# A change to a kernel

A Trainium2 kernel in raw Bass. Each change is traced through the code before it is run; then its result is given, and at the end why.

## The inputs

From the reference program:

~~~python
D_MODEL = 1024
BATCH = 1
SEQ = 128
DEPTH = 2
DEC_BATCH = 1
DEC_SEQ = 256
PAST_LEN = 128
GRID_W = 64
N_MIXERS = 2
N_HYENA_LAYERS = (DEPTH + 1) // 2
N_ATTN_LAYERS = DEPTH // 2
SHORT_CONV = 3
FILTER_HIDDEN = 64
N_BANDS = 16
POS_EMB_DIM = 1 + 2 * N_BANDS
DECAY_TARGET = 1e-2
FAST_DECAY_PCT = 0.3
SLOW_DECAY_PCT = 1.5
N_HEADS = 16
HEAD_DIM = D_MODEL // N_HEADS
WIN_ROWS = 8
WIN_COLS = 16
Q_BLOCK = 128
N_GROUPS = 4
EXPERTS_PER_GROUP = 4
N_EXPERTS = N_GROUPS * EXPERTS_PER_GROUP
TOP_K = 2
D_EXPERT = 512
DEEPNORM_ALPHA = (2 * DEPTH) ** 0.25
DEEPNORM_BETA = (8 * DEPTH) ** -0.25
LN_EPS = 1e-5
kernel_name = 'hybrid_hyena_natten_hmoe_diffusion_step'
~~~

The reference program's inputs, by name, type and shape:

~~~text
x_prompt: float32 [1, 128, 1024]
x_sample: float32 [1, 256, 1024]
cache_k: float32 [1, 1, 16, 128, 64]
cache_v: float32 [1, 1, 16, 128, 64]
c: float32 [1, 1024]
c_ctx: float32 [1024]
w_ada: float32 [2, 1024, 6144]
b_ada: float32 [2, 6144]
ln_g: float32 [2, 2, 1024]
ln_b: float32 [2, 2, 1024]
hy_w_in: float32 [1, 1024, 3072]
hy_b_in: float32 [1, 3072]
hy_conv_w: float32 [1, 3, 3072]
hy_conv_b: float32 [1, 3072]
hy_f_w1: float32 [1, 33, 64]
hy_f_b1: float32 [1, 64]
hy_f_w2: float32 [1, 64, 64]
hy_f_b2: float32 [1, 64]
hy_f_w3: float32 [1, 64, 2048]
hy_f_freq: float32 [1, 64]
hy_decay: float32 [1, 2048]
hy_d: float32 [1, 1024]
hy_w_out: float32 [1, 1024, 1024]
hy_b_out: float32 [1, 1024]
na_w_qkv: float32 [1, 1024, 3072]
na_b_qkv: float32 [1, 3072]
na_rpb: float32 [1, 16, 15, 31]
na_w_out: float32 [1, 1024, 1024]
na_b_out: float32 [1, 1024]
moe_w_group: float32 [2, 1024, 4]
moe_b_group: float32 [2, 4]
moe_w_expert: float32 [2, 1024, 16]
moe_b_expert: float32 [2, 16]
moe_w_up: float32 [2, 16, 1024, 1024]
moe_w_down: float32 [2, 16, 512, 1024]
~~~

## The kernel

This version passes the check below. Parts that the changes do not touch are left out, as marked.

~~~python
import math
from contextlib import ExitStack
import numpy as np
import concourse.bass as bass
from concourse import mybir
D = 1024
KT = D // 128
PROMPT, SAMPLE = 128, 256
TOK = PROMPT + SAMPLE
TT = TOK // 128
COND = [0, 1, 1]
DEPTH = 2
HEADS, DH = 16, 64
PAST = 128
GRID_W, ROWS, WIN_ROWS, WIN_COLS = 64, SAMPLE // 64, 8, 16
RPB_C = 2 * WIN_COLS - 1
RPB_H = (2 * WIN_ROWS - 1) * RPB_C
# ... lines 18 to 24 stand in the diff
ALPHA = (2 * DEPTH) ** 0.25
LN_EPS = 1e-5
PAD = TOK + 3
SEQ_AT = [(0, PROMPT, 1), (PROMPT, TOK, PROMPT + 2)]
# ... lines 29 to 57 stand in the diff
    return min(2 * n + 2, 2 * count - 1)
V_ADA, V_CC, V_CS, V_BQK = 0, 96, 104, 112
V_BIN, V_CW, V_CB = 128, 152, 224
# ... lines 61 to 67 stand in the diff
        a = np.outer(np.arange(L), w)
        return np.cos(a), np.sin(a)
# ... lines 70 to 72 left out
    cp, sp = tables(PROMPT)
    dft = np.concatenate([tiles(cs), tiles(ss), tiles(cs.T / SAMPLE), tiles(ss.T / SAMPLE),
# ... lines 75 to 92 left out
    moe = np.zeros((128, MC_COLS), np.float32)
    moe[:, MC_TRI:MC_TRI + 128] = np.triu(np.ones((128, 128)), 1)
    moe[:, MC_ONES:MC_ONES + 128] = 1.0
# ... lines 96 to 101 stand in the diff
    f32, i32 = mybir.dt.float32, mybir.dt.int32
    ACT = mybir.ActivationFunctionType
    ALU = mybir.AluOpType
    AX = mybir.AxisListType.X
    ctx = ExitStack()
    with ctx:
        origin = (nc.sbuf_base + 31) // 32 * 32
        def at(name, shape, offset, dt=f32):
            return nc.alloc_sbuf_tensor_at(name, shape, dt, offset=origin + offset)
        RA = RING * 16384
        RX0 = RA + 12288 + 12384
        RTOK = RX0 + 12384
        RK = RTOK + 12288
        RM = RK + 24576
        RS = RM + 15872
# ... lines 117 to 124 left out
        mh1 = at("mh1", [FH, TOK], RA + 4608)
        fw1 = at("fw1", [FEAT, FH], RA + 6144)
        fw2 = at("fw2", [FH, FH], RA + 6400)
# ... lines 128 to 134 stand in the diff
        V1 = at("V1", [128, 128], RX0 + 9728)
        V2 = at("V2", [128, 128], RX0 + 10240)
        qT = at("qT", [128, KT, TOK], RX0)
        oT = at("oT", [128, KT, TOK], RX0)
        mc = at("mc", [128, MC_COLS], RX0)
        tok = at("tok", [128, TT, D], RTOK)
# ... lines 141 to 151 left out
        dft = at("dft", [128, DFT_COLS], RM)
        tmp = at("tmp", [128, 2, 512], RM + 10240)
# ... lines 154 to 168 left out
        ex = at("ex", [128, 15], RM + 1472)
# ... lines 170 to 172 left out
        R = at("R", [128, 64], RM + 2112)
        t48 = at("t48", [128, TT, 16], RM + 2560)
        nbase = at("nbase", [128, 33], RM + 2752)
# ... lines 176 to 194 stand in the diff
        ident = at("ident", [128, 128], o); o += 512
        VT = at("VT", [128, 248], o); o += 992
        mod = [at(f"mod{l}", [128, 48, 2], o + 384 * l) for l in range(2)]; o += 768
        scond = at("scond", [128, KT, 32], o); o += 1024
        cond_sum = at("cond_sum", [128, 2], o); o += 32
# ... lines 200 to 205 left out
        nmax = at("nmax", [128, 48], RK + 14016)
        den = at("den", [128, 48], o); o += 192
# ... lines 208 to 214 stand in the diff
        expert_done = [sem(f"expert_done{l}") for l in range(DEPTH)]
        group_ready = sem("group_ready")
        evacuated = [sem(f"evacuated{b}") for b in range(8)]
        first_in, x_in, filt_in, rows_in, moe_in, att_in, dft_in = (
            sem(n) for n in ("first_in", "x_in", "filt_in", "rows_in", "moe_in", "att_in", "dft_in"))
        scond_ready, mod_ready, cond_cols = sem("scond_ready"), sem("mod_ready"), sem("cond_cols")
        cond_sum_ready = sem("cond_sum_ready")
        marg_ready, mh_ready, decay_ready, taps_ready = (
# ... lines 223 to 247 stand in the diff
            eng.wait_ge(w_loaded[i % RING], 16 * (i // RING + 1))
        def wait_group(eng, g):
# ... lines 250 to 252 left out
        def wait_all_evacuated(eng, end):
            for g in range(end - 8, end):
                wait_evacuated(eng, g)
        @block.sync
        def _(sp):
            def last_group(j):
                for l in range(DEPTH):
                    for seg, first, count in ADA_SEG[l]:
                        for n in range(count):
                            if ada_piece(l, first + n) == j:
# ... lines 263 to 274 stand in the diff
                    return
                for l in range(DEPTH):
                    m = W_AT[f"moe{l}"]
                    if m <= j < m + MOE_W:
                        sp.wait_ge(expert_done[l], (j - m) // 3 + 1)
                        return
                sp.wait_ge(group_ready, last_group(j) + 1)
            def load(i, src, k):
                wait_slot_free(i)
                sp.dma_start(w_view(i, k, 4096 // k), src.rearrange("(k p) n -> p k n", p=128)
                             ).then_inc(w_loaded[i % RING], 16)
            def experts(l):
                up, down = A["moe_w_up"][l], A["moe_w_down"][l]
                first = W_AT[f"moe{l}"]
# ... lines 289 to 298 left out
                with sp.Fori(1, EXPERTS // 2) as p:
                    for half in range(2):
                        expert(2 * p + half, first + 3 * half,
                               lambda c, half=half: sp.wait_ge(expert_done[l], 2 * p + half - 1) if c == 0 else None)
            for s in range(ADA_W):
                if s == 1:
# ... lines 305 to 320 stand in the diff
                load(W_AT["out1"] + s, A["na_w_out"][0][:, s * 512:(s + 1) * 512], 8)
            experts(1)
            for t in range(TT):
                sp.wait_ge(ln_done, 3 * TT + t + 1)
# ... lines 325 to 328 left out
        def _(pool):
# ... lines 330 to 337 left out
                pool.dma_start(fcol[:, i:i + 1], A[n].rearrange("a (p o) -> p (a o)", o=1)).then_inc(filt_in, 16)
            row_to_all(dabs[:], A["hy_decay"], 2 * D).then_inc(filt_in, 16)
# ... lines 340 to 351 stand in the diff
                row_to_all(rows[:, 1, :], A["ln_g"][l, which], D).then_inc(rows_in, 16)
                row_to_all(rows[:, 2, :], A["ln_b"][l, which], D).then_inc(rows_in, 16)
            def moe_side(l):
                S = moe_sems[l]
                pool.wait_ge(ln_done, TT * (2 * l + 1))
                pool.dma_start(wr[:, :, 0:4], A["moe_w_group"][l].rearrange("(k p) n -> p k n", p=128)).then_inc(moe_in, 16)
                pool.dma_start(wr[:, :, 4:20], A["moe_w_expert"][l].rearrange("(k p) n -> p k n", p=128)).then_inc(moe_in, 16)
                row_to_all(br[:, 0:4], A["moe_b_group"][l], 4).then_inc(moe_in, 16)
# ... lines 360 to 382 stand in the diff
            pool.wait_ge(ln_done, TT * 2)
            for i in range(2):
                src = A["na_rpb_rev"]
                first = RPB_H - (WIN_ROWS - 3) * RPB_C - WIN_COLS - (RPB_WIN - 1) + i * RPB_C
# ... lines 387 to 409 left out
        def _(pe):
            def bank(g):
                if g >= 8:
                    wait_evacuated(pe, g - 8)
                return ps[g % 8]
            def mm(out, lhsT, rhs, first=True, last=True):
                return nc.tensor.matmul(out, lhsT, rhs, start=first, stop=last)
            def ada(l, seg):
                name, first, count = ADA_SEG[l][seg]
                for n in range(count + 1):
                    if n < count:
                        i = ada_piece(l, first + n)
                        out = bank(G_AT[name] + ada_row(n))
                        wait_weights(pe, i)
                        w = w_view(i, 8, 512)
                        for k in range(KT):
                            q = slice(32 * (k % 4), 32 * (k % 4) + 32)
                            last = mm(out[q, :], scond[:, k, :], w[:, k, :], k < 4, k >= 4)
                        last.then_inc(group_ready, 1)
                    if n >= 1:
                        out = bank(G_AT[name] + ada_col(n - 1, count))
# ... lines 431 to 437 stand in the diff
                    for h in range(2):
# ... lines 439 to 498 left out
            pe.wait_ge(taps_ready, 1)
            spectrum("filtK", hsum, hdif)
            pe.wait_ge(mod_ready, 1)
# ... lines 502 to 517 stand in the diff
            spectrum("dft", tok, tok)
# ... lines 519 to 531 left out
            def project_out(l, src):
                for t in range(TT):
                    for h in range(OUT_W):
# ... lines 535 to 538 left out
                        for k in range(KT):
                            last = mm(out[:, :], src[:, k, t * 128:(t + 1) * 128], w[:, k, :], k == 0, k == KT - 1)
# ... lines 541 to 548 stand in the diff
                wait_all_evacuated(pe, G_AT[f"logit{l}"])
                pe.wait_ge(moe_in, 80 * (l + 1))
                out = bank(G_AT[f"logit{l}"])
                for t in range(TT):
# ... lines 553 to 560 stand in the diff
                for t in range(TT):
                    for u in range(t):
                        mm(out[:, 16 * t:16 * t + 16], ones, Msel[:, u, :], u == 0, False)
                    mm(out[:, 16 * t:16 * t + 16], tri, Msel[:, t, :], t == 0, True)
                for u in range(TT):
# ... lines 566 to 621 stand in the diff
            transpose_tiles("xm1", x, KT)
            wait_all_evacuated(pe, G_AT["qk"])
# ... lines 624 to 673 left out
            def weigh(u):
# ... lines 675 to 680 left out
                hs = slice(h * DH, (h + 1) * DH)
# ... lines 682 to 701 left out
        def _(act):
# ... lines 703 to 713 left out
            nc.scalar.activation(scond[:, :, 0:2].rearrange("p k c -> p c k"),
                                 VT[:, V_CC:V_CC + 16].rearrange("p (c k) -> p c k", c=2), ACT.Silu).then_inc(scond_ready, 1)
            def ada(l, seg, from_=0, to=ADA_W + 1):
                name, first, count = ADA_SEG[l][seg]
                for n in range(from_, min(to, count + 1)):
# ... lines 719 to 725 stand in the diff
                        f = 4 * (first + n - 1)
                        wait_group(act, g)
                        nc.scalar.activation(mod[l][:, f:f + 4, :].rearrange("p f c -> p (f c)"), ps[g % 8][:, 0:8],
                                             ACT.Copy).then_inc(evacuated[g % 8], 1)
# ... lines 730 to 754 left out
            act.wait_ge(mod_ready, 1)
# ... lines 756 to 762 stand in the diff
                for a, b, at_ in SEQ_AT:
# ... lines 764 to 769 stand in the diff
                g = G_AT["ut"] + n
# ... lines 771 to 773 left out
            def normalize(n, t):
                act.wait_ge(var_ready, TT * n + t + 1)
                nc.scalar.activation(sd[:, 0, t:t + 1], sd[:, 1, t:t + 1], ACT.Sqrt).then_inc(sd_ready, 1)
                act.wait_ge(mean_ready, TT * n + t + 1)
                nc.scalar.activation(x[:, t, :], x[:, t, :], ACT.Identity, bias=sd[:, 2, t:t + 1], scale=sd[:, 0, t:t + 1]
                                     ).then_inc(norm_done, 1)
            def moe(l):
# ... lines 781 to 791 stand in the diff
                    g = G_AT[f"tok{l}"] + n
# ... lines 793 to 841 stand in the diff
            for j in range(KT):
                g = G_AT["qk"] + KT + j
                wait_group(act, g)
                nc.scalar.activation(kT[:, j, :], ps[g % 8][:, 0:TOK], ACT.Identity,
                                     bias=VT[:, V_BQK + KT + j:V_BQK + KT + j + 1]).then_inc(evacuated[g % 8], 1)
# ... lines 847 to 871 left out
            def flipped(u):
                n = 128 if u < HEADS else 384
                act.wait_ge(t_ready, u + 1)
                if u >= 2:
                    act.wait_ge(pv_done, u - 1)
                nc.scalar.activation(PT[:, u % 2, 0:n], ps[3 + u % 2][:, 0:n], ACT.Copy).then_inc(pt_ready, 1)
# ... lines 878 to 885 left out
        def _(dve):
            v = nc.vector
            steps = [0]
            def link(ins):
                steps[0] += 1
                ins.then_inc(dve_step, 1)
                dve.wait_ge(dve_step, steps[0])
# ... lines 893 to 903 left out
            def ada(l):
                name, _, count = ADA_SEG[l][-1]
                wait_all_evacuated(dve, G_AT[name] + 2 * count)
                link(v.tensor_tensor(mod[l][:], mod[l][:], VT[:, V_ADA + 48 * l:V_ADA + 48 * l + 48].unsqueeze(2
                                     ).to_broadcast([128, 48, 2]), ALU.add))
                link(v.tensor_scalar_add(mod[l][:, 8:16, :], mod[l][:, 8:16, :], 1.0))
                v.tensor_scalar_add(mod[l][:, 32:40, :], mod[l][:, 32:40, :], 1.0).then_inc(mod_ready, 1)
                dve.wait_ge(mod_ready, l + 1)
# ... lines 912 to 929 left out
            for t in range(TT):
                dve.wait_ge(decay_ready, t + 1)
                for h in range(2):
                    hs = slice(h * 512, (h + 1) * 512)
# ... lines 934 to 965 left out
            v.memset(acc[:], 0.0).then_inc(guards_ready, 1)
# ... lines 967 to 973 stand in the diff
                W = PAD - 2
# ... lines 975 to 982 left out
                if part == 2:
                    ins = v.tensor_tensor(uT[:, j, 1:1 + W], uT[:, j, 1:1 + W], a[:, 1:1 + W], ALU.mult)
                    if j == KT - 1:
# ... lines 986 to 992 stand in the diff
                gc = G_AT["dft"] + 2 * n
# ... lines 994 to 1005 left out
            for j in range(KT):
                g = G_AT["inv"] + j
                wait_group(dve, g)
                for a, b, at_ in SEQ_AT:
                    last = v.tensor_tensor(yT[:, j, a:b], ps[g % 8][:, a:b], x0T[:, j, at_:at_ + b - a], ALU.mult)
# ... lines 1011 to 1034 left out
            def residual(l):
# ... lines 1036 to 1038 left out
                def add_projection(t):
                    for h in range(OUT_W):
                        g = G_AT[f"out{l}"] + OUT_W * t + h
                        hs = slice(h * 512, (h + 1) * 512)
# ... lines 1043 to 1055 left out
            def moe(l):
                S = moe_sems[l]
# ... lines 1058 to 1101 left out
                v.tensor_copy(NBi[:], nbase[:]).then_inc(nb_ready, 1)
                dve.wait_ge(nb_ready, l + 1)
                link(v.scalar_tensor_tensor(out=pos[:], in0=nbase[:, 16:32].unsqueeze(1).to_broadcast([128, TT, 16]),
# ... lines 1105 to 1142 stand in the diff
                g = G_AT["qk"] + j
                wait_group(dve, g)
                v.tensor_scalar(qT[:, j, :], ps[g % 8][:, 0:TOK], VT[:, V_BQK + j:V_BQK + j + 1], DH ** -0.5,
                                ALU.add, ALU.mult).then_inc(evacuated[g % 8], 1)
            dve.wait_ge(att_in, 80)
            for n in range(6):
                g = G_AT["v"] + n
                h, t = divmod(n, TT)
                hs = slice(h * 512, (h + 1) * 512)
# ... lines 1152 to 1204 left out
~~~

## The check

Each version is built for the chip and then run in the instruction-level simulator with its race detector on. The run must end, and the outputs must be finite and agree with the reference within bounds. A version can fail by a data race, a semaphore race, a deadlock, NaN or inf, wrong values, a read of memory that it has not written, or a refusal by the build. The simulator fills memory that was never written with NaN and refuses most reads of bytes that still belong to an earlier tile. The race detector takes semaphore waits and drains, with what follows from them, as order. Queue order serves between TensorE's matmuls and transposes, except in the row-tile case below; on another engine it does not order a compute instruction's write after an earlier compute instruction's read, whatever the distance. It also counts as data races, when nothing orders them, two engines on one PSUM bank and 32-partition quadrant, reads included; two matmuls from different row tiles of one tiling mode into one bank and quadrant; and two Pool instructions in which different Q7 cores both read or both write the same 16 partitions, the cores being counted from each operand's start partition. A wait on an engine's compute instruction covers its earlier compute instructions. Most reads of SBUF or PSUM bytes last written under another tensor's name are refused, padding included.

## Change 1, to the kernel above

~~~diff
--- before.py
+++ after.py
@@ -18,7 +18,7 @@
 RPB_WIN = 5 * RPB_C + GRID_W
 EXPERTS, GROUPS, PER_GROUP = 16, 4, 4
 FE = 512
-SLOT_TOK = 64
+SLOT_TOK = 32
 MAX_NB = TOK // SLOT_TOK
 MAX_BLOCKS = 2 * TOK // SLOT_TOK + EXPERTS
 FH, FEAT = 64, 33
@@ -29,29 +29,28 @@
 TILE_AT = [1, PROMPT + 2, PROMPT + 2 + 128]
 NEG = -1.0e30
 RING = 6
-ADA_EARLY = 6
 ADA_W, IN_W, OUT_W, QKV_W = 12, 6, 2, 6
 MOE_W = 3 * EXPERTS
 W_AT, W_N = {}, {}
 _at = 0
-for _name, _n in [("ada0", ADA_W), ("in", IN_W), ("out0", OUT_W), ("ada1", ADA_EARLY), ("moe0", MOE_W),
-                  ("ada1late", ADA_W - ADA_EARLY), ("qkv", QKV_W), ("out1", OUT_W), ("moe1", MOE_W)]:
+for _name, _n in [("ada0", ADA_W)] + [p for s in range(IN_W) for p in ((f"in_{s}", 1), (f"ada1_{s}", 2))] + [
+                  ("out0", OUT_W), ("moe0", MOE_W), ("qkv", QKV_W), ("out1", OUT_W), ("moe1", MOE_W)]:
     W_AT[_name], W_N[_name] = _at, _n
     _at += _n
 G_AT = {}
 _at = 0
 for _name, _n in [("vec", 2), ("ada0a", 6), ("mlp0", 1), ("ada0b", 4), ("mlp1", 1),
                   ("ada0c", 4), ("filt", 12), ("ada0d", 10), ("filtK", 12), ("gm0", 4), ("xm0", 8),
-                  ("in", 24), ("ut", 6), ("dft", 12), ("inv", 8), ("out0", 6), ("ada1a", 4), ("gf0", 4), ("xf0", 8),
-                  ("logit0", 1), ("ada1b", 4), ("rank0", 1), ("tok0", 6), ("ada1c", 4), ("ada1d", 12),
-                  ("gm1", 4), ("xm1", 8), ("qk", 16), ("v", 6), ("kout", 2), ("kctx", 2),
+                  *[p for s in range(IN_W) for p in ((f"in_{s}", 4), (f"ada1_{s}", 4))],
+                  ("ut", 6), ("dft", 12), ("inv", 8), ("out0", 6), ("gf0", 4), ("xf0", 8),
+                  ("logit0", 1), ("rank0", 1), ("tok0", 6), ("gm1", 4), ("xm1", 8), ("qk", 16), ("v", 6), ("kout", 2), ("kctx", 2),
                   ("ot", 8), ("out1", 6), ("gf1", 4), ("xf1", 8), ("logit1", 1), ("rank1", 1), ("tok1", 6)]:
     G_AT[_name] = _at
     _at += _n
 ADA_SEG = {0: [("ada0a", 0, 3), ("ada0b", 3, 2), ("ada0c", 5, 2), ("ada0d", 7, 5)],
-           1: [("ada1a", 0, 2), ("ada1b", 2, 2), ("ada1c", 4, 2), ("ada1d", ADA_EARLY, 6)]}
+           1: [(f"ada1_{s}", 2 * s, 2) for s in range(IN_W)]}
 def ada_piece(l, n):
-    return W_AT["ada1late"] + n - ADA_EARLY if l == 1 and n >= ADA_EARLY else W_AT[f"ada{l}"] + n
+    return W_AT[f"ada1_{n // 2}"] + n % 2 if l == 1 else W_AT["ada0"] + n
 def ada_row(n):
     return 0 if n == 0 else 2 * n - 1
 def ada_col(n, count):
@@ -61,7 +60,9 @@
 DFT_COLS = 2560
 MC_TRI, MC_ONES, MC_BEFORE, MC_THR = 0, 128, 256, 512
 MC_PREF = MC_THR + MAX_NB
-MC_COLS = MC_PREF + 4
+MC_IOTA = MC_PREF + 4
+MC_ROW = MC_IOTA + SLOT_TOK
+MC_COLS = MC_ROW + 1
 def shape_constants():
     def tables(L):
         w = 2 * np.pi * (np.arange(L) + 0.5) / (2 * L)
@@ -96,6 +97,8 @@
     moe[:, MC_BEFORE:MC_BEFORE + 256] = np.tril(np.ones((16, 16)), -1).reshape(-1)
     moe[:, MC_THR:MC_THR + MAX_NB] = np.arange(MAX_NB) * SLOT_TOK
     moe[:, MC_PREF:MC_PREF + 4] = [4, 3, 2, 1]
+    moe[:, MC_IOTA:MC_IOTA + SLOT_TOK] = np.arange(SLOT_TOK)
+    moe[:, MC_ROW] = np.arange(128) % SLOT_TOK
     return {"k_ident": np.eye(128, dtype=np.float32), "k_dft": dft, "k_feat": feat, "k_cols": cols,
             "k_band": band, "k_moe": moe}
 def build(nc, A, y_prompt, y_sample, new_k, new_v):
@@ -128,7 +131,10 @@
         Y = at("Y", [128, 3, 2, D], RA)
         otok = at("otok", [128, TT, D], RA)
         kT = at("kT", [128, KT, TOK], RA + 12288)
-        gath = at("gath", [128, 2, TT, D], RA)
+        gacc = at("gacc", [128, 2, 512], RA)
+        pos_all = at("pos_all", [128, 2, TOK], RA + 12288)
+        wk_all = at("wk_all", [128, 2, TOK], RA + 15360)
+        ohk = at("ohk", [128, 2, TOK], RA + 18432)
         x0T = at("x0T", [128, KT, PAD], RX0)
         dabs = at("dabs", [128, 2 * D], RX0)
         mh2 = at("mh2", [FH, TOK], RX0 + 8192)
@@ -176,19 +182,20 @@
         t256 = at("t256", [128, 256], RM + 2912)
         NBi = at("NBi", [128, 33], RM + 3936, i32)
         idxf = at("idxf", [128, 2, TT], RM + 4096)
-        idx = at("idx", [128, 2, TT], RM + 4128, i32)
         pos = at("pos", [128, TT, 16], RM + 4160)
         wk = at("wk", [128, 2, TT], RM + 4352)
-        xg = at("xg", [128, 4, 2, SLOT_TOK], RM + 5888)
-        sa = at("sa", [128, FE // 2], RM + 7936)
-        he = at("he", [128, FE // 2], RM + 8960)
-        heT = at("heT", [128, 2, 2, SLOT_TOK], RM + 9984)
-        xraw = at("xraw", [128, D // 2], RK + 12288)
-        ysb = at("ysb", [128, D // 2], RK + 16384)
-        arow_at = {0: at("arow0", [128, 2, 512], RS + 12288 + 4096), 1: at("arow1", [128, 2, 512], RA + 12288),
-                   2: at("arow2", [128, 2, 512], RX0)}
-        def arow(l, seg):
-            return arow_at[l + (l == 1 and seg == 3)]
+        xgT = at("xgT", [128, 2, 4, SLOT_TOK], RM + 5888)
+        xgs = at("xgs", [128, 256], RM + 6912)
+        sa = at("sa", [128, 128], RM + 7936)
+        he = at("he", [128, 128], RM + 8448)
+        heT = at("heT", [128, 128], RM + 8960)
+        ysb = at("ysb", [128, 256], RM + 9472)
+        ohT = at("ohT", [128, TT, 128], RM + 10496)
+        hot = at("hot", [128, TT, SLOT_TOK], RM + 12032)
+        oh2 = at("oh2", [128, 2, TT, SLOT_TOK], RM + 12416)
+        rel = at("rel", [128, 2 * TT], RM + 13184)
+        srow = at("srow", [128, 1], RM + 13216)
+        arow_at = [at("arow0", [128, 2, 512], RS + 12288 + 4096), at("arow1", [128, 2, 512], RTOK + 8192)]
         o = RS
         x = at("x", [128, TT, D], o); o += 12288
         gate = at("gate", [128, 2, D], o); o += 8192
@@ -208,7 +215,6 @@
         credit = at("credit", [128, 8], o); o += 32
         assert origin + o <= nc.sbuf_usable_end, (origin + o, nc.sbuf_usable_end)
         ps = [ctx.enter_context(nc.psum_tensor(f"bank{i}", [128, 512], f32)) for i in range(8)]
-        slots = nc.dram_tensor("slots", [(MAX_BLOCKS + 2) * SLOT_TOK, D], f32).ap()
         def sem(name):
             return ctx.enter_context(nc.semaphore(name))
         w_loaded = [sem(f"w_loaded{r}") for r in range(RING)]
@@ -223,25 +229,22 @@
             sem(n) for n in ("marg_ready", "mh_ready", "decay_ready", "taps_ready"))
         dabs_ready, guards_ready, z_ready, z_used, u_ready, Y_ready = (
             sem(n) for n in ("dabs_ready", "guards_ready", "z_ready", "z_used", "u_ready", "Y_ready"))
-        var_ready, sd_ready, mean_ready, norm_done, ln_done, dve_step, first_scaled = (
-            sem(n) for n in ("var_ready", "sd_ready", "mean_ready", "norm_done", "ln_done", "dve_step", "first_scaled"))
+        var_ready, sd_ready, mean_ready, norm_done, ln_done, dve_step = (
+            sem(n) for n in ("var_ready", "sd_ready", "mean_ready", "norm_done", "ln_done", "dve_step"))
         ex_ready, ex_done, M_ready, nb_ready, idx_ready = (
             sem(n) for n in ("ex_ready", "ex_done", "M_ready", "nb_ready", "idx_ready"))
         s_ready, max_ready, p_ready, t_ready, pt_ready, pv_done, o_evac, bm_ready = (
             sem(n) for n in ("s_ready", "max_ready", "p_ready", "t_ready", "pt_ready", "pv_done", "o_evac", "bm_ready"))
         kv_out = sem("kv_out")
-        zero_ready, zeros_out = sem("zero_ready"), sem("zeros_out")
-        all_stored = sem("all_stored")
-        blocks_done = sem("blocks_done")
+        spread_ready, spread_evac, wk_ready, acc_ready, acc_used = (
+            sem(n) for n in ("spread_ready", "spread_evac", "wk_ready", "acc_ready", "acc_used"))
         y_out = sem("y_out")
         moe_sems = []
         for l in range(DEPTH):
             moe_sems.append({n: sem(f"{n}{l}") for n in (
-                "slots_filled", "xraw0_in", "xraw_in", "flip_ready", "xg_ready", "up_ready", "sa_ready", "he_ready",
-                "t_ready", "heT_ready", "y_ready", "ysb_ready", "y_stored", "rows_back0_", "rows_back1_", "rows_back2_")})
+                "oh_pair", "oh_moved", "oh_ready", "gathered", "xgs_ready", "xg_turned", "xgT_ready", "up_ready", "sa_ready",
+                "he_ready", "he_turned", "heT_ready", "y_ready", "ysb_ready", "ohk_ready", "ohT_ready", "srow_ready", "combined")})
         block = ctx.enter_context(nc.Block())
-        def by_half(tile, first):
-            return [(tile[c * 64:(c + 1) * 64, :], slots[first, c * 512:(c + 1) * 512]) for c in range(2)]
         def w_view(i, k, n):
             return ring[i % RING][:, :].rearrange("p (k n) -> p k n", k=k)
         def wait_weights(eng, i):
@@ -263,12 +266,11 @@
                                 return G_AT[seg] + ada_row(n)
                     if 0 <= j - W_AT[f"out{l}"] < OUT_W:
                         return G_AT[f"out{l}"] + OUT_W * (TT - 1) + j - W_AT[f"out{l}"]
-                for name, group, groups in (("in", "in", 4), ("qkv", "qk", 4)):
-                    s = j - W_AT[name]
-                    if 0 <= s < W_N[name]:
-                        if name == "qkv" and s >= 4:
-                            return G_AT["v"] + TT * (s - 4) + TT - 1
-                        return G_AT[group] + groups * s + groups - 1
+                for s in range(IN_W):
+                    if j == W_AT[f"in_{s}"]:
+                        return G_AT[f"in_{s}"] + 3
+                s = j - W_AT["qkv"]
+                return G_AT["qk"] + 4 * s + 3 if s < 4 else G_AT["v"] + TT * (s - 4) + TT - 1
             def wait_slot_free(i):
                 j = i - RING
                 if j < 0:
@@ -305,16 +307,12 @@
                     sp.wait_ge(first_in, 128)
                 load(W_AT["ada0"] + s, A["w_ada"][0][:, s * 512:(s + 1) * 512], 8)
             for s in range(IN_W):
-                load(W_AT["in"] + s, A["hy_w_in"][0][:, s * 512:(s + 1) * 512], 8)
+                load(W_AT[f"in_{s}"], A["hy_w_in"][0][:, s * 512:(s + 1) * 512], 8)
+                for n in range(2 * s, 2 * s + 2):
+                    load(ada_piece(1, n), A["w_ada"][1][:, n * 512:(n + 1) * 512], 8)
             for s in range(OUT_W):
                 load(W_AT["out0"] + s, A["hy_w_out"][0][:, s * 512:(s + 1) * 512], 8)
-            for s in range(ADA_EARLY):
-                load(ada_piece(1, s), A["w_ada"][1][:, s * 512:(s + 1) * 512], 8)
             experts(0)
-            for s in range(ADA_EARLY, ADA_W):
-                if s == ADA_EARLY + 4:
-                    sp.wait_ge(moe_sems[0]["rows_back2_"], 32)
-                load(ada_piece(1, s), A["w_ada"][1][:, s * 512:(s + 1) * 512], 8)
             for s in range(QKV_W):
                 load(W_AT["qkv"] + s, A["na_w_qkv"][0][:, s * 512:(s + 1) * 512], 8)
             for s in range(OUT_W):
@@ -340,12 +338,6 @@
             pool.dma_start(dft[:], A["k_dft"]).then_inc(dft_in, 16)
             pool.dma_start(band[:], A["k_band"]).then_inc(dft_in, 16)
             pool.dma_start(tmp[0:1, :, :].rearrange("p a n -> p (a n)"), A["hy_d"]).then_inc(dft_in, 16)
-            pool.wait_ge(taps_ready, 1)
-            nc.gpsimd.memset(tmp[:], 0.0).then_inc(zero_ready, 1)
-            pool.wait_ge(zero_ready, 1)
-            pool.dma_start(slots.rearrange("(a p) d -> p a d", p=128),
-                           tmp[:].rearrange("p a n -> p (a n)").unsqueeze(1
-                           ).to_broadcast([128, (MAX_BLOCKS + 2) * SLOT_TOK // 128, D])).then_inc(zeros_out, 16)
             def load_rows(l, which, bias):
                 if bias is not None:
                     row_to_all(rows[:, 0, :], bias, D).then_inc(rows_in, 16)
@@ -360,23 +352,8 @@
                 row_to_all(br[:, 4:20], A["moe_b_expert"][l], 16).then_inc(moe_in, 16)
                 pool.dma_start(mc[:], A["k_moe"]).then_inc(moe_in, 16)
                 load_rows(l, 1, None)
-                pool.wait_ge(zeros_out, 16)
-                wait_all_evacuated(pool, G_AT[f"tok{l}"] + 6)
-                pool.wait_ge(idx_ready, l + 1)
-                for k in range(2):
-                    for t in range(TT):
-                        nc.gpsimd.indirect_dma_start(
-                            out=slots[:, :], out_offset=bass.IndirectOffsetOnAxis(ap=idx[:, k, t:t + 1], axis=0),
-                            in_=tok[:, t, :], in_offset=None).then_inc(S["slots_filled"], 16)
-                pool.wait_ge(S["slots_filled"], 96)
-                for on_chip, in_dram in by_half(xraw, slice(0, SLOT_TOK)):
-                    pool.dma_start(on_chip, in_dram).then_inc(S["xraw0_in"], 16)
-                pool.wait_ge(all_stored, l + 1)
-                for t in range(TT):
-                    for k in range(2):
-                        nc.gpsimd.indirect_dma_start(
-                            out=gath[:, k, t, :], out_offset=None, in_=slots[:, :],
-                            in_offset=bass.IndirectOffsetOnAxis(ap=idx[:, k, t:t + 1], axis=0)).then_inc(S[f"rows_back{t}_"], 16)
+                nc.gpsimd.memset(ysb[:], 0.0).then_inc(S["ysb_ready"], 1)
+                nc.gpsimd.memset(ohT[:], 0.0).then_inc(S["ohT_ready"], 1)
             pool.wait_ge(Y_ready, 6)
             load_rows(0, 0, A["hy_b_out"])
             moe_side(0)
@@ -431,7 +408,7 @@
                         wait_evacuated(pe, G_AT[name] + ada_row(n - 1))
                         for f in range(4):
                             last = mm(out[:, 2 * f:2 * f + 2],
-                                      arow(l, seg)[:, (first + n - 1) % 2, f * 128:(f + 1) * 128], cond_sum[:])
+                                      arow_at[l][:, (first + n - 1) % 2, f * 128:(f + 1) * 128], cond_sum[:])
                         last.then_inc(group_ready, 1)
             def gates(name, l, first_col):
                 for c in range(2):
@@ -502,16 +479,17 @@
             gates("gm0", 0, 16)
             pe.wait_ge(x_in, 32)
             transpose_tiles("xm0", x, KT)
-            wait_all_evacuated(pe, G_AT["in"])
+            wait_all_evacuated(pe, G_AT["in_0"])
             for s in range(IN_W):
-                i = W_AT["in"] + s
+                i = W_AT[f"in_{s}"]
                 wait_weights(pe, i)
                 w = w_view(i, 8, 512)
                 for f in range(4):
-                    out = bank(G_AT["in"] + 4 * s + f)
+                    out = bank(G_AT[f"in_{s}"] + f)
                     for k in range(KT):
                         last = mm(out[:, 0:TOK], w[:, k, f * 128:(f + 1) * 128], hT[:, k, :], k == 0, k == KT - 1)
                     last.then_inc(group_ready, 1)
+                ada(1, s)
             pe.wait_ge(u_ready, 1)
             to_tokens("ut", lambda j, t: uT[:, j, TILE_AT[t]:TILE_AT[t] + 128])
             wait_all_evacuated(pe, G_AT["dft"])
@@ -541,8 +519,6 @@
                         last.then_inc(group_ready, 1)
             def moe(l):
                 S = moe_sems[l]
-                if l == 0:
-                    ada(1, 0)
                 gates(f"gf{l}", l, 40)
                 pe.wait_ge(ln_done, TT * (2 * l + 1))
                 transpose_tiles(f"xf{l}", x, KT)
@@ -553,8 +529,6 @@
                     for k in range(KT):
                         last = mm(out[:, 20 * t:20 * t + 20], hT[:, k, t * 128:(t + 1) * 128], wr[:, k, :], k == 0, k == KT - 1)
                 last.then_inc(group_ready, 1)
-                if l == 0:
-                    ada(1, 1)
                 pe.wait_ge(M_ready, l + 1)
                 out = bank(G_AT[f"rank{l}"])
                 tri, ones = mc[:, MC_TRI:MC_TRI + 128], mc[:, MC_ONES:MC_ONES + 128]
@@ -566,56 +540,101 @@
                     last = mm(out[:, 48:64], ones, Msel[:, u, :], u == 0, u == TT - 1)
                 last.then_inc(group_ready, 1)
                 to_tokens(f"tok{l}", lambda j, t: hT[:, j, t * 128:(t + 1) * 128])
-                if l == 0:
-                    ada(1, 2)
-                wait_all_evacuated(pe, G_AT["ada1c"] + 4 if l == 0 else G_AT["tok1"] + 6)
+                wait_all_evacuated(pe, G_AT[f"tok{l}"] + 6)
+                first = W_AT[f"moe{l}"]
+                def gather():
+                    for t in range(TT):
+                        for j in range(4):
+                            last = mm(ps[1][32 * j:32 * j + 32, 0:256], hot[:, t, :], tok[:, t, 256 * j:256 * j + 256],
+                                      t == 0, t == TT - 1)
+                    last.then_inc(S["gathered"], 1)
+                def turn_gathered():
+                    for c in range(2):
+                        last = nc.tensor.transpose(ps[1][:, 256 + 128 * c:384 + 128 * c], xgs[:, 128 * c:128 * c + 128], ident[:])
+                    last.then_inc(S["xg_turned"], 1)
+                def combine(r, end=False):
+                    for o in (0, 2, 1, 3):
+                        t = (r + o % 2) % TT
+                        last = mm(ps[2 + 2 * t + o // 2][:, 256 * (o % 2):256 * (o % 2) + 256],
+                                  ohT[32 * o:32 * o + 32, t, :], ysb[32 * o:32 * o + 32, :], False,
+                                  end and r == max(t, (t - 1) % TT))
+                    return last
+                def clear():
+                    for b in range(2, 8):
+                        mm(ps[b][:, :], ohT[:, 0, :], tok[:, 0, 0:512], True, False)
+                pe.wait_ge(S["oh_ready"], 1)
+                gather()
+                pe.wait_ge(idx_ready, l + 1)
+                for k in range(2):
+                    for t in range(TT):
+                        last = mm(ps[2 + k][:, t * 128:(t + 1) * 128], idxf[:, k, t:t + 1].to_broadcast([128, 128]), ident[:])
+                pe.wait_ge(wk_ready, l + 1)
+                for k in range(2):
+                    for t in range(TT):
+                        last = mm(ps[4 + k][:, t * 128:(t + 1) * 128], wk[:, k, t:t + 1].to_broadcast([128, 128]), ident[:])
+                last.then_inc(spread_ready, 1)
+                pe.wait_ge(S["xgs_ready"], 1)
+                turn_gathered()
+                pe.wait_ge(S["xgT_ready"], 1)
+                pe.wait_ge(S["oh_ready"], 2)
+                gather()
+                pe.wait_ge(spread_evac, 4 * (l + 1))
+                pe.wait_ge(S["ysb_ready"], 1)
+                pe.wait_ge(S["ohT_ready"], 1)
+                clear()
                 pe.wait_ge(nb_ready, l + 1)
-                first = W_AT[f"moe{l}"]
-                def flip_block():
-                    for j in range(4):
-                        last = nc.tensor.transpose(ps[0][:, j * 128:(j + 1) * 128], xraw[:, j * 128:(j + 1) * 128], ident[:])
-                    last.then_inc(S["flip_ready"], 1)
-                pe.wait_ge(S["xraw0_in"], 32)
-                flip_block()
                 with pe.Fori(0, EXPERTS // 2) as p:
                     for half in range(2):
                         i0 = first + 3 * half
                         nb = pe.value_load(NBi[0:1, bass.ds(2 * p + half, 1)], min_val=1, max_val=MAX_NB)
                         base = pe.value_load(NBi[0:1, bass.ds(2 * p + half + 16, 1)], min_val=0, max_val=MAX_BLOCKS)
+                        pe.wait_ge(S["ysb_ready"], base + 1)
                         for c in range(3):
                             pe.wait_ge(w_loaded[(i0 + c) % RING], 16 * p + 16 * ((i0 + c) // RING + 1))
-                            mm(ps[7][0:2, 0:2], ident[:, 0:2], ident[:, 0:2])
+                            mm(ps[0][0:2, 0:2], ident[:, 0:2], ident[:, 0:2])
                         wup = [w_view(i0 + c, 4, 1024) for c in range(2)]
                         wd = w_view(i0 + 2, 4, 1024)
                         with pe.Fori(0, nb) as b:
                             w1 = base + b + 1
-                            pe.wait_ge(S["xg_ready"], w1)
+                            pe.wait_ge(S["ysb_ready"], w1)
                             for k in range(KT):
-                                w = wup[k // 4][:, k % 4, :].rearrange("p (g h n) -> p h g n", g=2, h=2)
-                                for h in range(2):
-                                    last = mm(ps[1][h * 64:(h + 1) * 64, :].rearrange("s (g n) -> s g n", g=2),
-                                              xg[:, k % 4, k // 4, :], w[:, h, :, :], k == 0, k == KT - 1)
+                                w = wup[k // 4][:, k % 4, :].rearrange("p (g q n) -> p q g n", g=2, q=4)
+                                for q in range(4):
+                                    last = mm(ps[0][32 * q:32 * q + 32, 0:256].rearrange("s (g n) -> s g n", g=2),
+                                              xgT[:, k % 2, k // 2, :], w[:, q, :, :], k == 0, k == KT - 1)
                             last.then_inc(S["up_ready"], 1)
-                            pe.wait_ge(S["xraw_in"], w1 * 32)
-                            flip_block()
+                            pe.wait_ge(S["ohT_ready"], w1)
+                            combine(0).then_inc(S["combined"], 1)
+                            pe.wait_ge(S["xgs_ready"], w1 + 1)
+                            turn_gathered()
+                            pe.wait_ge(S["combined"], w1 * 3 - 2)
+                            combine(1).then_inc(S["combined"], 1)
                             pe.wait_ge(S["he_ready"], w1)
-                            for c in range(2):
-                                last = nc.tensor.transpose(ps[2][:, c * 128:(c + 1) * 128], he[:, c * 128:(c + 1) * 128], ident[:])
-                            last.then_inc(S["t_ready"], 1)
+                            nc.tensor.transpose(ps[0][:, 256:384], he[:], ident[:]).then_inc(S["he_turned"], 1)
+                            pe.wait_ge(S["combined"], w1 * 3 - 1)
+                            combine(2).then_inc(S["combined"], 1)
                             pe.wait_ge(S["heT_ready"], w1)
-                            n = 0
-                            for c in range(2):
-                                for h in range(2):
-                                    for o in range(2):
-                                        last = mm(ps[3][o * 64:(o + 1) * 64, :], heT[:, c, h, :],
-                                                  wd[:, 2 * h + c, o * 512:(o + 1) * 512], n == 0, n == 3)
-                                    n += 1
+                            for q in range(4):
+                                for o in range(4):
+                                    last = mm(ps[0][32 * o:32 * o + 32, 0:256], heT[:, 32 * q:32 * q + 32],
+                                              wd[:, q, 256 * o:256 * o + 256], q == 0, q == 3)
                             last.then_inc(S["y_ready"], 1)
-                        mm(ps[7][0:2, 0:2], ident[:, 0:2], ident[:, 0:2]).then_inc(expert_done[l], 1)
-                pe.wait_ge(blocks_done, 2 * l + 2)
+                            pe.wait_ge(S["xgT_ready"], w1 + 1)
+                            pe.wait_ge(S["oh_ready"], w1 + 2)
+                            gather()
+                        pe.wait_ge(S["ysb_ready"], base + nb + 1)
+                        mm(ps[0][0:2, 0:2], ident[:, 0:2], ident[:, 0:2]).then_inc(expert_done[l], 1)
+                total = pe.value_load(NBi[0:1, 32:33], min_val=EXPERTS, max_val=MAX_BLOCKS)
+                pe.wait_ge(S["ohT_ready"], total + 1)
+                combine(0, True).then_inc(S["combined"], 1)
+                pe.wait_ge(S["combined"], total * 3 + 1)
+                combine(1, True).then_inc(S["combined"], 1)
+                pe.wait_ge(S["combined"], total * 3 + 2)
+                combine(2, True).then_inc(acc_ready, 1)
+                pe.wait_ge(S["xgs_ready"], total + 2)
+                pe.wait_ge(acc_used, 6 * (l + 1))
             project_out(0, yT)
             moe(0)
-            ada(1, 3)
             pe.wait_ge(mod_ready, 2)
             gates("gm1", 1, 16)
             pe.wait_ge(ln_done, TT * 2)
@@ -719,7 +738,7 @@
                     if n < count:
                         g = G_AT[name] + ada_row(n)
                         wait_group(act, g)
-                        nc.scalar.activation(arow(l, seg)[:, (first + n) % 2, :], ps[g % 8][:, :], ACT.Copy
+                        nc.scalar.activation(arow_at[l][:, (first + n) % 2, :], ps[g % 8][:, :], ACT.Copy
                                              ).then_inc(evacuated[g % 8], 1)
                     if n >= 1:
                         g = G_AT[name] + ada_col(n - 1, count)
@@ -756,7 +775,7 @@
             modulate_odd("xm0", 0, 0, 8)
             act.wait_ge(guards_ready, 1)
             for n in range(24):
-                g = G_AT["in"] + n
+                g = G_AT[f"in_{n // 4}"] + n % 4
                 wait_group(act, g)
                 if n >= 2:
                     act.wait_ge(z_used, n - 1)
@@ -764,6 +783,8 @@
                     last = nc.scalar.activation(zt[:, n % 2, at_:at_ + b - a], ps[g % 8][:, a:b], ACT.Identity,
                                                 bias=VT[:, V_BIN + n:V_BIN + n + 1])
                 last.then_inc(evacuated[g % 8], 1)
+                if n % 4 == 3:
+                    ada(1, n // 4)
             act.wait_ge(z_used, 24)
             act.wait_ge(u_ready, 1)
             for n in range(6):
@@ -781,11 +802,7 @@
                 S = moe_sems[l]
                 for t in range(TT):
                     normalize(2 * l, t)
-                if l == 0:
-                    ada(1, 0)
                 modulate_odd(f"xf{l}", l, 24, 32)
-                if l == 0:
-                    ada(1, 1)
                 act.wait_ge(ex_ready, l + 1)
                 nc.scalar.activation(ex[:], ex[:], ACT.Exp).then_inc(ex_done, 1)
                 for n in range(6):
@@ -793,49 +810,21 @@
                     wait_group(act, g)
                     nc.scalar.activation(tok[:, n // 2, (n % 2) * 512:(n % 2 + 1) * 512], ps[g % 8][:, :], ACT.Copy
                                          ).then_inc(evacuated[g % 8], 1)
-                if l == 0:
-                    ada(1, 2)
-                def fetch(first):
-                    for on_chip, in_dram in by_half(xraw, first):
-                        act.dma_start(on_chip, in_dram).then_inc(S["xraw_in"], 16)
-                def flipped(n):
-                    act.wait_ge(S["flip_ready"], n)
-                    nc.scalar.activation(xg[:].rearrange("p j c s -> p (j c s)"), ps[0][:, :], ACT.Copy).then_inc(S["xg_ready"], 1)
-                flipped(1)
-                fetch(slice(SLOT_TOK, 2 * SLOT_TOK))
+                def gathered(n):
+                    act.wait_ge(S["gathered"], n)
+                    nc.scalar.activation(xgs[:], ps[1][:, 0:256], ACT.Copy).then_inc(S["xgs_ready"], 1)
+                gathered(1)
+                gathered(2)
                 act.wait_ge(nb_ready, l + 1)
                 total = act.value_load(NBi[0:1, 32:33], min_val=EXPERTS, max_val=MAX_BLOCKS)
-                with act.Fori(0, total) as b:
-                    act.wait_ge(S["up_ready"], b + 1)
-                    nc.scalar.activation(sa[:], ps[1][:, 0:256], ACT.Silu).then_inc(S["sa_ready"], 1)
-                    flipped(b + 2)
-                    fetch(bass.ds(b * SLOT_TOK + 2 * SLOT_TOK, SLOT_TOK))
-                    act.wait_ge(S["ysb_ready"], b + 1)
-                    for on_chip, in_dram in by_half(ysb, bass.ds(b * SLOT_TOK, SLOT_TOK)):
-                        act.dma_start(in_dram, on_chip).then_inc(S["y_stored"], 16)
-                nc.scalar.activation(credit[:, 3:4], ident[:, 0:1], ACT.Copy).then_inc(blocks_done, 1)
-                act.wait_ge(S["y_stored"], total * 32 + 32)
-                act.wait_ge(S["xraw_in"], total * 32 + 32)
-                nc.scalar.activation(credit[:, 1:2], ident[:, 0:1], ACT.Copy).then_inc(all_stored, 1)
-                def scale_first(t):
-                    act.wait_ge(S[f"rows_back{t}_"], 32)
-                    nc.scalar.activation(gath[:, 0, t, :], gath[:, 0, t, :], ACT.Copy, scale=wk[:, 0, t:t + 1]
-                                         ).then_inc(first_scaled, 1)
-                if l == 0:
-                    act.wait_ge(blocks_done, 2)
-                    ada(1, 3, 0, 1)
-                scale_first(0)
-                scale_first(1)
-                if l == 0:
-                    ada(1, 3, 1, 2)
-                normalize(2 * l + 1, 0)
-                scale_first(2)
-                if l == 0:
-                    ada(1, 3, 2, 3)
-                normalize(2 * l + 1, 1)
-                normalize(2 * l + 1, 2)
-                if l == 0:
-                    ada(1, 3, 3)
+                with act.Fori(0, total) as g:
+                    act.wait_ge(S["up_ready"], g + 1)
+                    nc.scalar.activation(sa[:], ps[0][:, 0:128], ACT.Silu).then_inc(S["sa_ready"], 1)
+                    act.wait_ge(S["y_ready"], g + 1)
+                    nc.scalar.activation(ysb[:], ps[0][:, 0:256], ACT.Copy).then_inc(S["ysb_ready"], 1)
+                    gathered(g + 3)
+                for t in range(TT):
+                    normalize(2 * l + 1, t)
             moe(0)
             act.wait_ge(mod_ready, 2)
             modulate_odd("xm1", 1, 0, 8)
@@ -967,7 +956,7 @@
             dve.wait_ge(guards_ready, 1)
             modulate_even("xm0", 0, 0, 8)
             for n in range(24):
-                g = G_AT["in"] + n
+                g = G_AT[f"in_{n // 4}"] + n % 4
                 part, j = divmod(n, KT)
                 wait_evacuated(dve, g)
                 z, a = zt[:, n % 2, :], acc[:, n % 2, :]
@@ -986,7 +975,7 @@
                         ins.then_inc(u_ready, 1)
                     else:
                         link(ins)
-            dve.wait_ge(zeros_out, 16)
+            ada(1)
             for n in range(6):
                 q, h = divmod(n, 2)
                 hs = slice(h * 512, (h + 1) * 512)
@@ -1105,38 +1094,72 @@
                                             scalar=float(SLOT_TOK), in1=rk, op0=ALU.mult, op1=ALU.add))
                 for k, m in enumerate((M1, M2)):
                     link(v.tensor_tensor(t48[:], m[:], pos[:], ALU.mult))
-                    link(v.tensor_reduce(idxf[:, k, :], t48[:], AX, ALU.add))
-                v.tensor_copy(idx[:], idxf[:]).then_inc(idx_ready, 1)
+                    ins = v.tensor_reduce(idxf[:, k, :], t48[:], AX, ALU.add)
+                    if k == 0:
+                        link(ins)
+                ins.then_inc(idx_ready, 1)
+                def one_hot(n):
+                    dve.wait_ge(S["oh_moved"], n + 1)
+                    v.tensor_tensor(oh2[:].rearrange("p k t s -> p (k t) s"),
+                                    mc[:, MC_IOTA:MC_IOTA + SLOT_TOK].unsqueeze(1).to_broadcast([128, 2 * TT, SLOT_TOK]),
+                                    rel[:].unsqueeze(2).to_broadcast([128, 2 * TT, SLOT_TOK]), ALU.is_equal
+                                    ).then_inc(S["oh_pair"], 1)
+                    dve.wait_ge(S["oh_pair"], n + 1)
+                    v.tensor_scalar_add(rel[:], rel[:], -float(SLOT_TOK)).then_inc(S["oh_moved"], 1)
+                    if not (isinstance(n, int) and n == 0):
+                        dve.wait_ge(S["gathered"], n)
+                    v.tensor_tensor(hot[:], oh2[:, 0, :, :], oh2[:, 1, :, :], ALU.add).then_inc(S["oh_ready"], 1)
+                    dve.wait_ge(S["oh_ready"], n + 1)
+                dve.wait_ge(idx_ready, l + 1)
+                v.tensor_copy(rel[:], idxf[:].rearrange("p k t -> p (k t)")).then_inc(S["oh_moved"], 1)
+                one_hot(0)
                 dve.wait_ge(ex_done, l + 1)
                 link(v.tensor_reduce(mx[:, 3, :], ex[:, 0:12].rearrange("p (t g) -> p t g", t=TT), AX, ALU.add))
                 link(v.tensor_scalar_add(mx[:, 4, :], ex[:, 12:15], 1.0))
                 link(v.tensor_tensor(mx[:, 3, :], mx[:, 3, :], mx[:, 4, :], ALU.mult))
                 link(v.reciprocal(wk[:, 0, :], mx[:, 3, :]))
-                link(v.tensor_tensor(wk[:, 1, :], wk[:, 0, :], ex[:, 12:15], ALU.mult))
-                v.memset(credit[:, 2:3], 0.0).then_inc(S["y_stored"], 32)
+                v.tensor_tensor(wk[:, 1, :], wk[:, 0, :], ex[:, 12:15], ALU.mult).then_inc(wk_ready, 1)
+                v.tensor_copy(srow[:], mc[:, MC_ROW:MC_ROW + 1]).then_inc(S["srow_ready"], 1)
+                dve.wait_ge(spread_ready, l + 1)
+                for k in range(2):
+                    v.tensor_copy(pos_all[:, k, :], ps[2 + k][:, 0:TOK]).then_inc(spread_evac, 1)
+                    v.tensor_copy(wk_all[:, k, :], ps[4 + k][:, 0:TOK]).then_inc(spread_evac, 1)
+                def turned(n):
+                    dve.wait_ge(S["xg_turned"], n)
+                    v.tensor_copy(xgT[:].rearrange("p c j s -> p (c j s)"), ps[1][:, 256:512]).then_inc(S["xgT_ready"], 1)
+                one_hot(1)
+                turned(1)
+                dve.wait_ge(spread_evac, 4 * (l + 1))
                 total = dve.value_load(NBi[0:1, 32:33], min_val=EXPERTS, max_val=MAX_BLOCKS)
-                with dve.Fori(0, total) as b:
-                    dve.wait_ge(S["sa_ready"], b + 1)
-                    v.tensor_tensor(he[:], sa[:], ps[1][:, 256:512], ALU.mult).then_inc(S["he_ready"], 1)
-                    dve.wait_ge(S["t_ready"], b + 1)
-                    v.tensor_copy(heT[:].rearrange("p c h s -> p (c h s)"), ps[2][:, 0:256]).then_inc(S["heT_ready"], 1)
-                    dve.wait_ge(S["y_ready"], b + 1)
-                    dve.wait_ge(S["y_stored"], b * 32 + 32)
-                    v.tensor_copy(ysb[:], ps[3][:, :]).then_inc(S["ysb_ready"], 1)
-                v.memset(credit[:, 5:6], 0.0).then_inc(blocks_done, 1)
+                with dve.Fori(0, total) as g:
+                    one_hot(g + 2)
+                    dve.wait_ge(S["sa_ready"], g + 1)
+                    v.tensor_tensor(he[:], sa[:], ps[0][:, 128:256], ALU.mult).then_inc(S["he_ready"], 1)
+                    dve.wait_ge(S["he_turned"], g + 1)
+                    v.tensor_copy(heT[:], ps[0][:, 256:384]).then_inc(S["heT_ready"], 1)
+                    turned(g + 2)
+                    dve.wait_ge(S["srow_ready"], g + 1)
+                    for k in range(2):
+                        v.scalar_tensor_tensor(out=ohk[:, k, :], in0=pos_all[:, k, :], scalar=srow[:], in1=wk_all[:, k, :],
+                                               op0=ALU.is_equal, op1=ALU.mult).then_inc(S["ohk_ready"], 1)
+                    dve.wait_ge(S["ohk_ready"], g * 2 + 2)
+                    dve.wait_ge(S["combined"], g * 3 + 3)
+                    v.tensor_tensor(ohT[:].rearrange("p t n -> p (t n)"), ohk[:, 0, :], ohk[:, 1, :], ALU.add
+                                    ).then_inc(S["ohT_ready"], 1)
+                    v.tensor_scalar_add(srow[:], srow[:], float(SLOT_TOK)).then_inc(S["srow_ready"], 1)
                 dve.wait_ge(rows_in, 80 * (l + 1))
+                dve.wait_ge(acc_ready, l + 1)
                 def add_experts(t):
-                    dve.wait_ge(first_scaled, TT * l + t + 1)
-                    dve.wait_ge(S[f"rows_back{t}_"], 32)
-                    link(v.scalar_tensor_tensor(out=gath[:, 0, t, :], in0=gath[:, 1, t, :], scalar=wk[:, 1, t:t + 1],
-                                                in1=gath[:, 0, t, :], op0=ALU.mult, op1=ALU.add))
-                    link(v.tensor_tensor(gath[:, 0, t, :], gath[:, 0, t, :], gate[:, COND[t], :], ALU.mult))
-                    link(v.scalar_tensor_tensor(out=x[:, t, :], in0=x[:, t, :], scalar=ALPHA, in1=gath[:, 0, t, :],
-                                                op0=ALU.mult, op1=ALU.add))
+                    for h in range(2):
+                        hs = slice(h * 512, (h + 1) * 512)
+                        v.tensor_tensor(gacc[:, h, :], ps[2 + 2 * t + h][:, :], gate[:, COND[t], hs], ALU.mult
+                                        ).then_inc(acc_used, 1)
+                    dve.wait_ge(acc_used, 6 * l + 2 * t + 2)
+                    link(v.scalar_tensor_tensor(out=x[:, t, :], in0=x[:, t, :], scalar=ALPHA,
+                                                in1=gacc[:].rearrange("p h n -> p (h n)"), op0=ALU.mult, op1=ALU.add))
                 sum_and_norm(2 * l + 1, add_experts)
             residual(0)
             moe(0)
-            ada(1)
             gates("gm1")
             modulate_even("xm1", 1, 0, 8)
             for j in range(KT):
~~~

### Trace

1. Hunks in order.
- SLOT_TOK goes 64 to 32, so MAX_NB=12 and MAX_BLOCKS=40.
- Layer 1's ada weights and groups interleave with "in".
- mc gains IOTA (32 columns) and ROW.
- gath gives way to gacc, pos_all, wk_all, ohk at RA. New xgT, xgs, sa, he, heT, ysb, ohT, hot, oh2, rel, srow stand at RM. arow1 moves to RTOK+8192.
- The DRAM slots and their semaphores go; spread/acc semaphores come, and the per-layer list now has 18 names.
- SP loads are reordered. Pool loses the zero fill and indirect DMAs and gains two memsets.
- PE: `ada(1, s)` moves into the in loop, and one-hot gather and combine use banks 1 to 7.
- ACT: xgs, sa and ysb copies. DVE: earlier `ada(1)`, one_hot, ohT, gacc.

2. Weight and group numbering. ada0 is 0..11, the in/ada1 pairs fill 12..29, out0 30, moe0 32, qkv 80, out1 86, moe1 88. moe0 was 26 and is now 32: both are slot 2 mod 6, so the Fori slots stay fixed. For the slot of i=32, j=26 is ada_piece(1,9), found through ADA_SEG. For i=86, j=80 falls through to qkv s=0. For i=92, j=86 matches out1 first. Each seg has rows 0,1 and cols `min(2n+2, 2*count-1)` = 2,3, so four groups, the order in which PE makes them.

3. Can ada(1) collide inside the in loop? arow halves alternate 0,1. ACT waits both column groups of seg s before seg s+1's first row copy, so PE has read the halves. arow1 lies on tok[:, 2, :]; ACT writes tok for "ut" only after a ut group, which follows PE's last arow read. Other tenants of RTOK+8192 at that time stand in lines left out. DVE's `ada(1)` waits through ada1_5 + 4, the segment's end, and scond and cond_sum are in the permanent area.

4. Removed waits. `zeros_out` guarded tmp against the Pool fill, which is gone with it. `rows_back2_` on SP guarded the old RA overlay, also gone. Pool now passes moe_side early, but its next step is `pool.wait_ge(ln_done, TT * 2)`, which is after moe(0)'s norm; that in turn follows ACT's last `gathered` and PE's acc_ready.

5. RM bytes: xgT 5888+1024=6912, xgs to 7936, sa 8448, he 8960, heT 9472, ysb 10496, ohT 12032, hot 12416, oh2 13184, rel 13208, srow 13216..13220, below 15872. None overlap. ysb lies on dft and ohT on tmp, but Pool's memsets follow `ln_done` of the previous norm, after PE's DFT work.

6. Slot mapping. hot[token,t,s] is 1 when position minus 32n equals s. gather writes ps[1][32j+s, c] = x[s, 256j+c]. Turning chunk c gives xgT[p,c,j,s] = x[s, 256j+128c+p]; k=2j+c, and `xgT[:, k % 2, k // 2, :]` agrees. Up splits 1024 as (g,q,n) = (2,4,128), so gate is columns 0:128 and up 128:256 of quadrant q. After the turn, heT columns 32q.. hold FE chunk q, paired with `wd[:, q, ...]`. y row 32o+s holds columns 256o..256o+255.

7. Return mapping. The broadcast lhsT against ident gives pos_all[any row, token]. srow = row%32 + 32g, so ohk is weight where the token sits in block g. combine puts o in bank 2+2t+o//2, half o%2, which is D column 256o. Over r=0,1,2 every (o,t) occurs once: even o takes t=r, odd o t=r+1.

8. Do combine's row tiles meet in one bank? r=0 uses banks 2,3 (o=0,2) and 4,5 (o=1,3): four distinct banks. r=1 returns to 4,5 with row tiles 0,2, so order is needed: `pe.wait_ge(S["combined"], w1 * 3 - 2)` is 1 at w1=1, met by r=0's last matmul, which covers its earlier ones. r=2 waits 2. Next block's r=0 returns to bank 2, last hit by r=2's tile 1; it waits ohT_ready 2, which DVE posts after `combined` g*3+3 = 3. At the tail, ohT_ready total+1 implies combined total*3, and the next waits are total*3+1 and +2. Ordered throughout. Start partition 96 is an allowed row position in the Trainium skill's tensor-engine page.

9. Accumulation. clear uses start=True over all 512 columns of banks 2..7 with ohT zero and tok finite: zeros, bits set. Per the Trainium skill's PSUM page, later matmuls without the first flag then add. Nothing else writes banks 2..7 until the tail: dummies, up, turn of he and y use ps[0], gather ps[1]. clear waits all groups evacuated and `spread_evac` 4(l+1).

10. First trip, g=0, w1=1. up reads xgT from turned(1), awaited before the second gather. combine(0) needs ohT_ready 1 (memset) and multiplies zeros. turn needs xgs_ready 2, from gathered(2). DVE's one_hot(2) needs gathered 2, already issued. he_ready 1, heT_ready 1, y. Then gather needs xgT_ready 2 and oh_ready 3, both posted by DVE in this trip without needing y. DVE's ohT waits combined 3, before y. No cycle. Middle g=5: ysb_ready 6 = memset + 5 copies; combine uses block 4's ysb and ohT, a consistent lag of one. Last: PE waits ysb_ready base+nb+1 and combines the final block at the tail.

11. Banks 0 and 1 among engines. ACT reads ps[0] for sa, then DVE after sa_ready; PE transposes after he_ready, writes y after heT_ready, next up after ysb_ready. Bank 1: ACT reads gather, PE turns after xgs_ready, DVE copies, PE gathers after xgT_ready. No two at once. After the loop PE waits xgs_ready total+2 and acc_used before regrouping banks.

12. Same-engine write-after-read on DVE. oh2: previous add awaited by oh_ready. rel: oh_pair. hot: gathered n means PE has read version n-1. ohk of trip g after ohT's read in g-1: srow_ready g+1 awaits the srow add that follows that read. srow: ohk_ready 2g+2. gacc between t: link on the x update. xgs, xgT, heT, sa, he, ysb rewrites all stand behind a PE increment later than their reads.

13. Mixed increments: ysb_ready and ohT_ready get one from Pool, the rest from ACT or DVE. PE waits value 1 of each before clear, and ACT's and DVE's increments need later PE work, so no wait can be met by the wrong one.

14. Does gacc at RA clobber something live? hT's address is left out; if there, its last PE reads precede acc_ready. otok is also at RA, but its users are in left-out lines; its place beside oT and the "ot" groups suggests attention output, finished before out1.

15. New operands: DVE he and gacc each take one PSUM input; ohk takes a [128,1] scalar; Pool touches SBUF only. mc's new columns arrive by the same DMA as k_moe. t256 must hold 16*12=192 if used for thresholds, and 256 suffices; those lines are left out.

16. Weighing: no fault found. The riskiest access is combine's different row tiles returning to one open bank; the `combined` waits, with ohT_ready behind `g * 3 + 3`, close it. What remains is hidden tenants of RTOK+8192, RM above 11008 and the RA area. The forecast is a pass.

Verdict before the run: it passes the check (chance of passing: 77 in 100).

### Result

The version passed the check. It also gave the right result on a Trainium2 chip.

## Why change 1 passed

A near version failed with a data race:

~~~text
PsumBankConflict: PSUM bank conflict (core 0): PE WRITE(bank4) and the earlier PE WRITE(bank4) both use PSUM bank 4, partitions 0-31, and nothing orders them: the earlier instruction is PE instruction #834 and engine PE is only synchronized with PE instructions through #819. PSUM collision: two Tensor Engine matmuls from different row tiles (stationary operands at SBUF partitions 32 and 0, tiling mode 32x128) write the same PSUM bank quadrant (partitions 0-127 and 0-127) without ordering. The PE array runs different row tiles of one tiling mode concurrently; on trn2 this is NRT error 1004 (PSUM_COLLISION) at 4 or more fp32 columns per matmul and silently wrong sums at 1-2 columns.
[cut]
~~~

From that version to this one:

~~~diff
--- before.py
+++ after.py
@@ -244,5 +244,5 @@
             moe_sems.append({n: sem(f"{n}{l}") for n in (
                 "oh_pair", "oh_moved", "oh_ready", "gathered", "xgs_ready", "xg_turned", "xgT_ready", "up_ready", "sa_ready",
-                "he_ready", "he_turned", "heT_ready", "y_ready", "ysb_ready", "ohk_ready", "ohT_ready", "srow_ready")})
+                "he_ready", "he_turned", "heT_ready", "y_ready", "ysb_ready", "ohk_ready", "ohT_ready", "srow_ready", "combined")})
         block = ctx.enter_context(nc.Block())
         def w_view(i, k, n):
@@ -553,11 +553,14 @@
                         last = nc.tensor.transpose(ps[1][:, 256 + 128 * c:384 + 128 * c], xgs[:, 128 * c:128 * c + 128], ident[:])
                     last.then_inc(S["xg_turned"], 1)
-                def combine(start=False):
-                    for r in range(TT):
-                        for o in (0, 2, 1, 3):
-                            t = (r + o % 2) % TT
-                            last = mm(ps[2 + 2 * t + o // 2][:, 256 * (o % 2):256 * (o % 2) + 256],
-                                      ohT[32 * o:32 * o + 32, t, :], ysb[32 * o:32 * o + 32, :], start, False)
+                def combine(r, end=False):
+                    for o in (0, 2, 1, 3):
+                        t = (r + o % 2) % TT
+                        last = mm(ps[2 + 2 * t + o // 2][:, 256 * (o % 2):256 * (o % 2) + 256],
+                                  ohT[32 * o:32 * o + 32, t, :], ysb[32 * o:32 * o + 32, :], False,
+                                  end and r == max(t, (t - 1) % TT))
                     return last
+                def clear():
+                    for b in range(2, 8):
+                        mm(ps[b][:, :], ohT[:, 0, :], tok[:, 0, 0:512], True, False)
                 pe.wait_ge(S["oh_ready"], 1)
                 gather()
@@ -579,5 +582,5 @@
                 pe.wait_ge(S["ysb_ready"], 1)
                 pe.wait_ge(S["ohT_ready"], 1)
-                combine(True)
+                clear()
                 pe.wait_ge(nb_ready, l + 1)
                 with pe.Fori(0, EXPERTS // 2) as p:
@@ -602,9 +605,13 @@
                             last.then_inc(S["up_ready"], 1)
                             pe.wait_ge(S["ohT_ready"], w1)
-                            combine()
+                            combine(0).then_inc(S["combined"], 1)
+                            pe.wait_ge(S["xgs_ready"], w1 + 1)
+                            turn_gathered()
+                            pe.wait_ge(S["combined"], w1 * 3 - 2)
+                            combine(1).then_inc(S["combined"], 1)
                             pe.wait_ge(S["he_ready"], w1)
                             nc.tensor.transpose(ps[0][:, 256:384], he[:], ident[:]).then_inc(S["he_turned"], 1)
-                            pe.wait_ge(S["xgs_ready"], w1 + 1)
-                            turn_gathered()
+                            pe.wait_ge(S["combined"], w1 * 3 - 1)
+                            combine(2).then_inc(S["combined"], 1)
                             pe.wait_ge(S["heT_ready"], w1)
                             for q in range(4):
@@ -620,5 +627,9 @@
                 total = pe.value_load(NBi[0:1, 32:33], min_val=EXPERTS, max_val=MAX_BLOCKS)
                 pe.wait_ge(S["ohT_ready"], total + 1)
-                combine().then_inc(acc_ready, 1)
+                combine(0, True).then_inc(S["combined"], 1)
+                pe.wait_ge(S["combined"], total * 3 + 1)
+                combine(1, True).then_inc(S["combined"], 1)
+                pe.wait_ge(S["combined"], total * 3 + 2)
+                combine(2, True).then_inc(acc_ready, 1)
                 pe.wait_ge(S["xgs_ready"], total + 2)
                 pe.wait_ge(acc_used, 6 * (l + 1))
@@ -1133,4 +1144,5 @@
                                                op0=ALU.is_equal, op1=ALU.mult).then_inc(S["ohk_ready"], 1)
                     dve.wait_ge(S["ohk_ready"], g * 2 + 2)
+                    dve.wait_ge(S["combined"], g * 3 + 3)
                     v.tensor_tensor(ohT[:].rearrange("p t n -> p (t n)"), ohk[:, 0, :], ohk[:, 1, :], ALU.add
                                     ).then_inc(S["ohT_ready"], 1)
~~~

The likeliest place to break is `combine`. Its four stationary operands sit at SBUF partitions 0, 32, 64 and 96, so they are different row tiles, and different `r` reuse a bank. Round 0 reaches bank 4 with `o=1, t=1` (partition 32). Round 1 reaches it with `o=0, t=1` (partition 0).

The rule comes from the message, and the tensor-tiling quotation on the PSUM page agrees: TensorE queue order does not separate different row tiles of one tiling mode on one bank and quadrant.

The near version ran all rounds in one loop with no wait. Its message names bank 4 with operands at 32 and 0, which fits that pair. Which call it was is not named; likely the first, `combine(True)`.

Here each round touches four distinct banks: 2,3,4,5, then 4,5,6,7, then 6,7,2,3. `pe.wait_ge(S["combined"], w1 * 3 - 2)` and `w1 * 3 - 1` order the rounds. `clear()` replaces the opening combine with one full-height matmul per bank.

Between blocks, `dve.wait_ge(S["combined"], g * 3 + 3)` precedes the `ohT_ready` increment that the next `combine(0)` awaits. It also keeps DVE from rewriting `ohT` while `combine(2)`, now issued after `he_turned`, still reads it. The tail repeats the waits at `total * 3 + 1` and `+ 2`.

The trace in hindsight. The forecast was right. Step 8 decided it. Its banks, row tiles and `combined` values recount correctly, and its hazard is the one the near version met. 

Step 4's "guarded the old RA overlay" is a guess: the removed SP wait held a `load`, which writes the ring through `w_view`, and no printed line ties that `load` to RA.

Step 12 leaves out `ohT`'s rewrite; the `g * 3 + 3` wait cited in step 8 closes it.

Steps 3, 14 and 15 rest partly on left-out lines: the tenants of RTOK+8192, `hT`, `otok` and the threshold code. The run settles these for the simulator, and the chip gave the right result.

To carry over. When small matmuls from several row tiles accumulate into shared PSUM banks, list bank, quadrant and row tile for each issue and look for a semaphore wait or an explicit drain between any two different row tiles of one tiling mode on one bank and quadrant, across loop trips and at the tail too.
